# A change to a kernel

A Trainium2 kernel in raw Bass. Each change is traced through the code before it is run; then its result is given, and at the end why.

## The inputs

From the reference program:

~~~python
D_MODEL = 1024
BATCH = 1
SEQ = 512
DEPTH = 2
DEC_BATCH = 8
DEC_SEQ = 1
PAST_LEN = 2048
PAGE_SIZE = 128
N_A_LAYERS = DEPTH // 2
N_B_LAYERS = DEPTH - N_A_LAYERS
GROUP_CH = 16
N_GROUPS = D_MODEL // GROUP_CH
STATE_P = 64
DT_MIN = 0.001
DT_MAX = 0.1
N_HEADS = 16
HEAD_NOPE = 64
HEAD_ROPE = 32
HEAD_V = 64
KV_RANK = 256
Q_RANK = 384
ROPE_BASE = 10000.0
Q_BLOCK = 128
D_FF = 2816
FFN_RES = 0.5
EPS = 1e-6
NEG_BIG = -1e30
kernel_name = "yoco_s5_mla_macaron_step"
~~~

The reference program's inputs, by name, type and shape:

~~~text
x_prompt: float32 [1, 512, 1024]
x_sample: float32 [8, 1, 1024]
state_s5_re: float32 [1, 8, 64, 64]
state_s5_im: float32 [1, 8, 64, 64]
cache_ckv: float32 [160, 128, 256]
cache_kpe: float32 [160, 128, 32]
page_table: int32 [8, 16]
ffn_norm: float32 [2, 2, 1024]
ffn_w_gate: float32 [2, 2, 1024, 2816]
ffn_w_up: float32 [2, 2, 1024, 2816]
ffn_w_down: float32 [2, 2, 2816, 1024]
mix_norm: float32 [2, 1024]
s5_a_re: float32 [1, 64, 64]
s5_a_im: float32 [1, 64, 64]
s5_log_dt: float32 [1, 64]
s5_b_re: float32 [1, 64, 64, 16]
s5_b_im: float32 [1, 64, 64, 16]
s5_c_re: float32 [1, 64, 16, 64]
s5_c_im: float32 [1, 64, 16, 64]
s5_d: float32 [1, 1024]
s5_w_glu_v: float32 [1, 1024, 1024]
s5_w_glu_g: float32 [1, 1024, 1024]
mla_w_dq: float32 [1, 1024, 384]
mla_q_norm: float32 [1, 384]
mla_w_uq: float32 [1, 384, 16, 96]
mla_qn_norm: float32 [1, 64]
mla_qr_norm: float32 [1, 32]
mla_w_o: float32 [1, 1024, 1024]
kv_in_norm: float32 [1024]
kv_w_dkv: float32 [1024, 288]
kv_c_norm: float32 [256]
kv_kpe_norm: float32 [32]
kv_w_uk: float32 [256, 16, 64]
kv_w_uv: float32 [256, 16, 64]
~~~

## The kernel

This version passes the check below. Parts that the changes do not touch are left out, as marked.

~~~python
import math
from contextlib import ExitStack
import numpy as np
import concourse.bass as bass
from concourse import mybir
F32 = mybir.dt.float32
F32R = mybir.dt.float32r
I32 = mybir.dt.int32
ALU = mybir.AluOpType
ACT = mybir.ActivationFunctionType
AX = mybir.AxisListType
P = 128
D = 1024
KD = D // P
SEQ = 512
NB = 8
TOK = SEQ + NB
QTR = TOK // 4
HALF = TOK // 2
FF = 2816
NF = FF // P
HF = NF // 2
EPS = 1e-6
NG = 64
GC = 16
NS = 64
# ... lines 27 to 30 left out
QP = 4
NPAIR = NG // 2
NH = 16
DN = 64
DR = 32
DQ = DN + DR
DV = 64
R = 256
RT = R // P
QR = 384
QT = QR // P
# ... lines 42 to 46 left out
SCALE = float(DQ) ** -0.5
HP = 32
NQ = P // HP
KB = PAST // NQ
# ... lines 51 to 68 stand in the diff
MAGIC = 12582912.0
TWO_PI = (6.28125, 0.0019350051879882812, 3.01991598e-07)
PI_IN = 3.1415925
def constants():
# ... lines 73 to 80 left out
    inv = (np.float32(10000.0) ** (-np.arange(DR // 2, dtype=np.float32) / np.float32(DR // 2))).astype(np.float32)
    pos = np.concatenate([np.arange(SEQ), np.full(NB, PAST)]).astype(np.float32)
    ang = (pos[None, :] * inv[q % (DR // 2)][:, None]).astype(np.float32)
    c[:, C_COS:C_COS + TOK] = np.cos(ang)
    c[:, C_SIN:C_SIN + TOK] = np.sin(ang)
# ... lines 86 to 97 stand in the diff
    def __init__(self):
        self.nk = []
        self.dmas = []
        self.at = {}
    def add(self, name, nk, dmas=1):
        self.at.setdefault(name, len(self.nk))
        self.nk.append(nk)
        self.dmas.append(dmas)
    def arrived(self, n):
        return 16 * sum(self.dmas[m] for m in range(n % 2, n + 1, 2))
def plan():
    s = Slots()
    def ffn(name):
        for _ in range(2 * NF):
            s.add(name, KD)
        for _ in range(2 * KD):
            s.add(name + "d", HF)
    ffn("ffn00")
    for _ in range(2 * KD):
        s.add("glu", KD)
    ffn("ffn01")
    s.add("kv", KD)
    s.add("kv", KD)
    s.add("kv", KD, 4)
# ... lines 122 to 129 stand in the diff
        s.add("wo", KD)
    ffn("ffn11")
    return s
class Chain:
    def __init__(self, eng, sem):
        self.eng, self.sem, self.n = eng, sem, 0
    def __call__(self, ins):
        self.n = self.n + 1
        ins.then_inc(self.sem, 1)
        self.eng.wait_ge(self.sem, self.n)
def yoco_step(nc, inp, out):
    slots = plan()
# ... lines 142 to 144 left out
    with ctx:
        def take(scope, *tensors):
            return [scope.enter_context(nc.sbuf_tensor(*t)) for t in tensors]
        def sem(name):
            return ctx.enter_context(nc.semaphore(name))
# ... lines 150 to 154 left out
        x, sq, ta, tb, cst, gain, cT, kpT, ones, epsc, sd, rstd, rstc, rbc = take(
# ... lines 156 to 159 left out
        raw = take(ctx, *[(f"raw{j}", [P, HF * P], F32) for j in range(2)])
        wh = take(ctx, *[(f"wh{j}", [P, HF * P], F32R) for j in range(2)])
        wl = take(ctx, *[(f"wl{j}", [P, HF * P], F32R) for j in range(2)])
        lpw, fcm, lst, pt = take(ctx, ("lpw", [NG, 2, L, NS], F32), ("fcm", [NG, 2, NS], F32),
                                 ("lst", [P, 2, 4, NPAIR], F32), ("pt", [1, NB * NPG], I32))
        with ExitStack() as s:
            xin, xsin, grow = take(s, ("xin", [P, 4, D], F32), ("xsin", [NB, D], F32),
# ... lines 167 to 169 left out
        with ExitStack() as s:
            u, xs, bz, cz, s0, sn, lpz, fz = take(
# ... lines 172 to 182 left out
        with ExitStack() as s:
            kpad, ckf, kpf, kw, cko, cks = take(s, ("kpad", [P, 35, TOK], F32), ("ckf", [P, RT, TOK], F32),
                                                ("kpf", [P, TOK], F32), ("kw", [P, RT + 1, TOK], F32),
                                                ("cko", [P, 4, R + DR], F32), ("cks", [NB, R + DR], F32))
        with ExitStack() as s:
# ... lines 188 to 201 stand in the diff
                        ("pp", [P, 2, 4, SEQ], F32), ("pT", [P, 2, 10 * P], F32), ("mx", [P, 4], F32),
                        ("nm", [P, 2, 4], F32), ("sm", [P, 2, 4], F32), ("rs", [P, 2, 4], F32))
            with ExitStack() as m:
                uv, cb, kb, cbT, kbT, mb, nmb, lb, pb, pbT, ob, mrow, lrow, grow1, nrow, trow, own_s, own_w = take(
                    m, ("uv", [P, RT, NH * DV], F32), ("cb", [P, 2, NPG, R], F32), ("kb", [P, 2, NPG, DR], F32),
# ... lines 207 to 210 left out
        ps = ctx.enter_context(nc.psum_tensor("ps", [P, 8, 512], F32))
        xsm = tb[:, 0, 0:2 * NPAIR * NB].rearrange("p (r n b) -> p r n b", r=2, n=NPAIR)
        nwt, wsel = (tb[:, i, 0:NB * HP].rearrange("p (b h) -> p b h", b=NB) for i in range(2))
        def prm(j, n=1):
            src, j = (cT[0:NG].rearrange("p r t -> p (r t)"), j) if j < 16 else (kpT[0:NG, :], j - 16)
# ... lines 216 to 221 left out
        ident = cst[:, C_ID:C_ID + P]
        cosT, sinT = cst[:, C_COS:C_COS + TOK], cst[:, C_SIN:C_SIN + TOK]
        w_in = [sem("w_in0"), sem("w_in1")]
        w_hi, w_lo, w_used = sem("w_hi"), sem("w_lo"), sem("w_used")
        x_in = [sem(f"x_in{j}") for j in range(5)]
        c_in, g_in, p_in, g_zero, filled = sem("c_in"), sem("g_in"), sem("p_in"), sem("g_zero"), sem("filled")
        id_in, gf_in, x_free = sem("ident_in"), sem("ffn_gain_in"), sem("x_free")
        g_tr, g_rdy, x_tr, x_upd, sq_rdy, ss_done = (sem(n) for n in ("g_tr", "g_rdy", "x_tr", "x_upd", "sq_rdy", "ss_done"))
        std_rdy, rstd_rdy, rb_rdy = sem("std_rdy"), sem("rstd_rdy"), sem("rb_rdy")
        xn_rdy, xh_rdy, xl_rdy = sem("xn_rdy"), sem("xh_rdy"), sem("xl_rdy")
        f_sig, f_g, f_u, f_t, f_h, f_hi, f_lo, g_sig = (sem(n) for n in ("f_sig", "f_g", "f_u", "f_t", "f_h", "f_hi", "f_lo", "g_sig"))
        m_zero, d_o2, t_in, s_cz, s_ue, s_uz = sem("mla_zero"), sem("dec_o_head"), sem("trig_in"), sem("s5_ct_zero"), sem("s5_u_blocks"), sem("s5_u_zero")
        s_cpi, s_lam = sem("s5_cp_im"), sem("s5_lam_done")
        dch, ach, gch = sem("dch"), sem("ach"), sem("gch")
        pa, pd, pe_p = sem("par_act"), sem("par_dve"), sem("par_pe")
        s_in, s_tr, s_u, s_z, s_be, s_mu, s_e, s_ev, s_bb, s_bp, s_wb, s_x, s_xe = (sem("s5_" + n) for n in (
            "in", "tr", "u", "zero", "be", "mu", "lam", "lam_sb", "bb", "bp", "wb", "x", "x_sb"))
        s_sn, s_cp, s_ctp, s_ct, s_kp, s_k, s_yp, s_y1, s_y2, s_y3, s_y4 = (sem("s5_" + n) for n in (
            "sample", "cp", "ct_ps", "ct", "k_ps", "k", "y_ps", "y", "y_sq", "y_arg", "y_sig"))
# ... lines 241 to 248 stand in the diff
            "k", "k_sb", "v_sb", "qs", "s", "max", "exp", "p", "tr", "tr_a", "tr_d", "o", "oh", "ol", "kpe"))
        d_in, d_kin = [sem("dec_in0"), sem("dec_in1")], [sem("dec_kin0"), sem("dec_kin1")]
        d_uv, d_pt, d_t, d_ta, d_td, d_s, d_m, d_e, d_pt2, d_pe, d_o, d_oe, d_rt, d_w, d_we, d_ws, d_wp, d_l, d_fin, d_of, d_oh, d_ol = (
            sem("dec_" + n) for n in ("uv", "pt", "tr", "tr_a", "tr_d", "s", "max", "exp", "p_tr", "p_sb", "o", "o_sb", "rows",
                                      "logw", "w", "w_norm", "w_ps", "lat_ps", "fin", "of", "oh", "ol"))
        y_tr, y_sb, y_out = sem("y_tr"), sem("y_sb"), sem("y_out")
        UPD = {"load": 0, "ffn00": 8, "glu": 16, "ffn01": 24, "ffn10": 32, "wo": 40, "ffn11": 48}
        SQ = {"load": 0, "ffn00": 8, "glu": 16, "ffn01": 24, "c": 32, "kp": 34, "ffn10": 35, "dq": 43, "wo": 46}
        HID = {"ffn00": 0, "ffn01": NF, "ffn10": 2 * NF, "ffn11": 3 * NF}
        NORM = {"ffn00": 1, "s5": 2, "ffn01": 3, "kv": 4, "ckv": 5, "mla": 6, "dq": 7, "ffn11": 8}
        GEN = {"ffn00": 0, "glu": 8, "ffn01": 16, "kv": 24, "ffn10": 32, "mla": 40, "ffn11": XQ + QT}
# ... lines 260 to 266 left out
        DQ0, UQ0, PR0, WO0 = at["dq"], at["uq"], at["pair"], at["wo"]
        def halves(ap):
            return ap.rearrange("p (h t) -> p h t", h=2)
        def banks(b, rows=P):
            return ps[0:rows, b:b + 2, 0:HALF]
        def pieces(cuts, size=QTR):
            got = []
            for t in range(-(-TOK // size)):
                a, e = t * size, min(t * size + size, TOK)
                for n, (lo, hi) in enumerate(cuts):
                    if max(a, lo) < min(e, hi):
# ... lines 278 to 283 stand in the diff
                         for g in range(first, past)]
                if free is not None:
                    eng.wait_ge(*free)
                for g, page in zip(range(first, past), found):
                    eng.dma_start(cb[:, j, g, :], inp["cache_ckv"][bass.ds(page, 1)].rearrange("a p r -> p (a r)")).then_inc(arrived[j], 16)
                    eng.dma_start(kb[:, j, g, :], inp["cache_kpe"][bass.ds(page, 1)].rearrange("a p r -> p (a r)")).then_inc(arrived[j], 16)
            return pages
        def chunk_scan(own, tt, tmp, lo, hi, done=None):
# ... lines 292 to 314 left out
        def _(sp):
# ... lines 316 to 319 left out
            def load(n, par, src, nk, width=P):
                if not (isinstance(n, int) and n < 2):
                    sp.wait_ge(w_lo, n - 1)
                sp.dma_start(raw[par][:, 0:nk * width].rearrange("p (k m) -> p k m", m=width), src).then_inc(w_in[par], 16)
            def ffn(name):
                b, (l, h) = at[name], LAYER[name]
                par = b % 2
                gate = inp["ffn_w_gate"][l, h].rearrange("(k p) f -> p k f", p=P)
                up = inp["ffn_w_up"][l, h].rearrange("(k p) f -> p k f", p=P)
                down = inp["ffn_w_down"][l, h].rearrange("(k p) f -> p k f", p=P)
# ... lines 330 to 353 left out
            for r, nm_ in enumerate(("re", "im")):
                sp.dma_start(bnat[:, r, :, :], inp[f"s5_b_{nm_}"][0].rearrange("(n h) p c -> (h p) n c", h=2)).then_inc(s_in, 16)
                sp.dma_start(cz[:, r, :, :], inp[f"s5_c_{nm_}"][0].rearrange("(t g) c p -> (g c) t p", g=8)).then_inc(s_in, 16)
# ... lines 357 to 366 left out
            sp.wait_ge(w_lo, KV + 1)
            for j in range(4):
                sp.dma_start(raw[(KV + 2) % 2][:, 0:KD * P].rearrange("p (k r m) -> p k r m", k=KD, r=4)[:, :, j, :],
                             dkv[:, :, R:R + DR]).then_inc(w_in[(KV + 2) % 2], 16)
            ffn("ffn10")
            dq = inp["mla_w_dq"][0].rearrange("(k p) f -> p k f", p=P)
# ... lines 373 to 381 stand in the diff
                n, par = i * 2 + (PR0 + j), (PR0 + j) % 2
                sp.wait_ge(w_lo, n - 1)
                for o, src in ((0, ukd), (RT, uvd)):
                    sp.dma_start(raw[par][:, o * P:(o + RT) * P].rearrange("p (t m) -> p t m", m=P),
# ... lines 386 to 393 stand in the diff
            wo = inp["mla_w_o"][0].rearrange("(k p) f -> p k f", p=P)
            for j in range(2):
                load(WO0 + j, (WO0 + j) % 2, wo[:, :, j * P:j * P + P], KD)
            sp.wait_ge(d_pt, 16)
            pages = page_loader(sp, d_in, 0, SP_PG)
            pages(0, 0, (a_ol, NH // 2))
            pages(1, 1)
            sp.dma_start(uv[:, :, :], uvd).then_inc(d_uv, 16)
# ... lines 402 to 408 left out
            sp.wait_ge(y_sb, KD // 2)
            sp.dma_start(out[0][0].rearrange("(t p) d -> p t d", p=P)[:, :, 0:512], yo[:, :, 0:512]).then_inc(y_out, 16)
# ... lines 411 to 418 left out
        def _(act):
            own = Chain(act, ach)
            run = nc.scalar.activation
            act.dma_start(cst[:, 0:P], inp["consts"][:, 0:P]).then_inc(id_in, 16)
            act.dma_start(cst[:, P:C_COS], inp["consts"][:, P:C_COS]).then_inc(c_in, 16)
            act.dma_start(cst[:, C_ST:C_COLS], inp["consts"][:, C_ST:C_COLS]).then_inc(c_in, 16)
            act.dma_start(cst[0:NG, C_COS:C_COS + D], inp["consts"][0:NG, C_GRP:C_ALL]).then_inc(c_in, 16)
            for r, nm_ in enumerate(("re", "im")):
                act.dma_start(prm(r), inp[f"s5_a_{nm_}"][0]).then_inc(p_in, 16)
            act.dma_start(prm(2)[:, 0:1], inp["s5_log_dt"][0].rearrange("(g a) -> g a", a=1)).then_inc(p_in, 16)
            act.dma_start(pt[:, :], inp["page_table"].rearrange("b (g a) -> a (b g)", a=1)).then_inc(d_pt, 16)
            def hi(n, par_, width=None):
                if isinstance(n, int) and n >= total:
                    return
                size = slots.nk[n] * P if width is None else width
                act.wait_ge(w_in[par_], slots.arrived(n))
                if n >= 2:
                    act.wait_ge(w_used, n - 1)
# ... lines 437 to 442 stand in the diff
                act.wait_ge(w_used, i * step + (n0 - 1))
                run(wh[par_][:, 0:size], raw[par_][:, 0:size], ACT.Copy).then_inc(w_hi, 1)
            def square(tick, par_, src, upd):
                act.wait_ge(upd[0], upd[1])
                if not (isinstance(tick, int) and tick < 2):
                    act.wait_ge(ss_done, tick - 1)
                run(sq[0:src.shape[0], par_, 0:TOK], src, ACT.Square).then_inc(sq_rdy, 1)
            def std(tick, width, n):
                act.wait_ge(ss_done, tick)
                run(sd[:, 0:QTR], ps[:, 4, 0:QTR], ACT.Sqrt, bias=epsc[:, 0:1], scale=1.0 / width).then_inc(std_rdy, 1)
            def high(name, k):
                g = GAIN[name]
                run(xh[:, k, :], x[:, k, :], ACT.Copy, scale=gain[:, g + k:g + k + 1]).then_inc(xh_rdy, 1)
# ... lines 456 to 469 left out
            def ffn(name):
# ... lines 471 to 511 left out
                def updated(d, tick, par_, upd):
# ... lines 513 to 515 left out
                    src = x[:, d, :] if isinstance(d, int) else x[:, bass.ds(d, 1), :].rearrange("p a t -> p (a t)")
# ... lines 517 to 577 left out
            def out_matrices(t):
# ... lines 579 to 581 left out
                src = ps[0:NS, 3:8, :].rearrange("p b (k q h c) -> p (b k) q h c", k=4, q=QP, h=2)
                for h in range(2):
                    rows = slice(NS * h, NS * h + NS)
# ... lines 585 to 627 left out
            act.wait_ge(w_used, KV + 3)
            high("ffn10", KD - 1)
            for k in range(RT + 1):
                act.wait_ge(k_ev, k + 1)
                run(kw[:, k, :], kpf[:, :] if k == RT else ckf[:, k, :], ACT.Square).then_inc(sq_rdy, 1)
            ffn("ffn10")
# ... lines 634 to 674 stand in the diff
            for j in range(4):
                last = run(kk[DN:DQ, j, :], kpT[DN:DQ, 0:SEQ], ACT.Copy)
            last.then_inc(a_kp, 1)
# ... lines 678 to 684 left out
            def softmax(g, j):
                if not (isinstance(g, int) and g < 2):
                    act.wait_ge(a_t, g - 1)
                for n, tiles in enumerate(S_STEPS):
                    act.wait_ge(a_m, g * NSS + n + 1)
                    for t in tiles:
                        b, c = S_AT[t]
                        last = run(pp[:, j, t, 0:P * (t + 1)], ps[:, b, c:c + P * (t + 1)], ACT.Exp,
                                   bias=nm[:, j, t:t + 1], scale=SCALE, accum_out=sm[:, j, t:t + 1])
# ... lines 694 to 751 left out
        def _(dve):
            own = Chain(dve, dch)
            V = nc.vector
            tt, stt, ts, copy = V.tensor_tensor, V.scalar_tensor_tensor, V.tensor_scalar, V.tensor_copy
            def lo(n, par_, width=None):
                if isinstance(n, int) and n >= total:
                    return
                size = slots.nk[n] * P if width is None else width
                dve.wait_ge(w_hi, n + 1)
# ... lines 761 to 766 stand in the diff
                tt(wl[par_][:, 0:size], raw[par_][:, 0:size], wh[par_][:, 0:size], ALU.subtract).then_inc(w_lo, 1)
            def rms(n, dst=rstd, cols=QTR):
                dve.wait_ge(std_rdy, n)
                V.reciprocal(dst[:, 0:cols], sd[:, 0:cols]).then_inc(rstd_rdy, 1)
# ... lines 771 to 774 left out
            def low(name, k, at_):
                g = GAIN[name]
                dve.wait_ge(xh_rdy, at_ + 1)
                stt(xl[:, k, :], x[:, k, :], gain[:, g + k:g + k + 1], xh[:, k, :], ALU.mult, ALU.subtract).then_inc(xl_rdy, 1)
            dve.wait_ge(x_tr, 1)
            own(copy(x[:, :, SEQ:TOK], ps[:, 5, 0:KD * NB].rearrange("p (k b) -> p k b", b=NB)))
            for k in range(KD):
                dve.wait_ge(x_tr, k + 2)
                copy(x[:, k, 0:SEQ], ps[:, (2, 3, 6, 7)[k % 4], :]).then_inc(x_upd, 1)
# ... lines 784 to 907 left out
            for w in range(2):
                for h in range(2):
                    for c, r, sign in ((0, 0, 1.0), (1, 1, 1.0), (2, 1, -1.0), (3, 0, 1.0)):
                        first = (2 * w + r) * NG + h
                        last = ts(lst[NS * h:NS * h + NS, w, c, :], ps[0:NS, 3, first:first + NG - 1:2], sign, None, ALU.mult)
            last.then_inc(pe_p, 1)
            def blocks(t):
                if t >= 2:
                    dve.wait_ge(s_x, t - 1)
                for q in range(QP):
                    rows = slice(32 * q, 32 * q + 32)
# ... lines 919 to 1015 left out
            for k in range(RT):
                dve.wait_ge(w_used, KV + k + 1)
                tt(halves(ckf[:, k, :]), banks(2 * k), halves(rbc[:, :]), ALU.mult).then_inc(k_ev, 1)
# ... lines 1019 to 1021 left out
            dve.wait_ge(w_used, KV + 3)
            tt(halves(kpf[:, :]), banks(4), halves(rbc[:, :]), ALU.mult).then_inc(k_ev, 1)
            ffn("ffn10")
            los(DQ0 + 1)
            rms_row("mla")
            los(DQ0 + 2)
            for k in range(QT - 1):
                dve.wait_ge(w_used, DQ0 + k + 1)
                tt(halves(cqf[:, k, :]), banks(2 * k), halves(rbc[:, :]), ALU.mult)
            los(UQ0, QT * DQ)
# ... lines 1032 to 1038 stand in the diff
                tt(cql[:, k, :], ta[:, k % 2, :], cqh[:, k, :], ALU.subtract).then_inc(xl_rdy, 1)
            for k in range(QT):
                if k >= 2:
                    dve.wait_ge(xl_rdy, XQ + k - 1)
                stt(halves(ta[:, k % 2, :]), halves(cqf[:, k, :]), gain[:, G_Q + k:G_Q + k + 1],
                    banks(6), ALU.mult, ALU.mult).then_inc(xn_rdy, 1)
                if k >= 1:
                    split_q(k - 1)
            split_q(QT - 1)
# ... lines 1048 to 1080 stand in the diff
                    dve.wait_ge(a_o, 2 * i - 2)
                copy(vv[:, j, :, :], ps[:, 7, :].rearrange("p (t m) -> p t m", t=4)).then_inc(a_ve, 1)
            def maximum(g, j):
                if not (isinstance(g, int) and g < 1):
# ... lines 1085 to 1100 left out
                    last = ts(p_, p_, rs[:, j, t:t + 1], None, ALU.mult)
                last.then_inc(a_p, 1)
            def probs(g, j):
                dve.wait_ge(a_t, g + 1)
# ... lines 1105 to 1119 stand in the diff
                        values(i + 1, (i + 1) % 2)
                    if g + 1 < NH:
                        normalise(g + 1, 1 - j)
                    if j == 1:
                        dve.wait_ge(a_oh, i + 1)
                        tt(xl[:, i, 0:SEQ], ps[:, 6, :], xh[:, i, 0:SEQ], ALU.subtract).then_inc(a_ol, 1)
            def turned(b):
                for q in range(1, 9, 2):
                    dve.wait_ge(d_t, b * 9 + (q + 1))
                    copy(cbT[:, q // 4, (q % 4) * 512:(q % 4) * 512 + 512], ps[:, q % 2, :]).then_inc(d_td, 1)
# ... lines 1130 to 1193 left out
        def _(pe):
            mm = nc.tensor.matmul
            def product(n, par_, nk, srcs, bank, width=P, ready=None, first=True, last=True, free=False, each=None):
                h_, l_, k0 = srcs
                pe.wait_ge(w_lo, n + 1)
                for k in range(nk):
                    if ready is not None:
                        pe.wait_ge(ready[0], ready[1] + k + 1)
                    for m, (w, srcs_) in enumerate(((wh, (h_, l_)), (wl, (h_,)))):
                        for half in range(2):
                            for s, src in enumerate(srcs_):
                                got = mm(ps[0:width, bank + half, 0:HALF], w[par_][:, k * width:k * width + width],
                                         src[:, k0 + k, half * HALF:half * HALF + HALF],
                                         start=first and k == 0 and m == 0 and s == 0, stop=last and k == nk - 1 and m == 1)
                    if free and k < nk - 1:
                        got.then_inc(x_free, 1)
                    if each is not None and k < nk - 1:
                        each(k)
                got.then_inc(w_used, 1)
            X = (xh, xl, 0)
            def turn(dst, src, rows=P):
                return nc.tensor.transpose(dst, src, ident[0:rows, 0:rows])
# ... lines 1216 to 1245 left out
            def ffn(name):
                b, F, U, S, G = at[name], HID[name], UPD[name], SQ.get(name), GEN[name]
# ... lines 1248 to 1266 left out
                else:
# ... lines 1268 to 1272 left out
                    else:
                        pe.wait_ge(x_upd, {"ffn01": UPD["glu"], "ffn11": UPD["wo"]}[name] + KD - 1)
                        product(b, b % 2, KD, X, 0, ready=(xl_rdy, G))
                    sums(last, last % 2, False)
                    product(b + 1, 1 - b % 2, KD, X, 2)
                    if name == "ffn00":
                        pe.wait_ge(c_in, 48)
                        pe.wait_ge(g_in, 176)
                        turn(ps[:, 5, 0:G_ROWS], grow[0:G_ROWS, :], G_ROWS).then_inc(g_tr, 1)
                    spread_rms(name, HALVES)
                    hidden(1, b + 2)
                with pe.Fori(1, NF // 2) as i:
                    for j in range(2):
                        hidden(i * 2 + j, i * 4 + (b + 2 * j))
                def down(d, n, j, prev=None):
# ... lines 1288 to 1401 left out
            def turn_out(t):
# ... lines 1403 to 1409 left out
                for k in range(2 * L + 4):
                    j, r = divmod(k, 2)
                    if j == 0:
                        src = cz[:, r, t, :]
                    elif j <= L:
                        src = cp[:, t % 2, r, (j - 1) * NS:j * NS]
                    else:
                        src = bz[:, t, r, :]
# ... lines 1418 to 1476 left out
            product(DQ0 + 1, (DQ0 + 1) % 2, KD, X, 2)
            spread_rms("mla", HALVES)
            product(DQ0 + 2, (DQ0 + 2) % 2, KD, X, 4)
# ... lines 1480 to 1536 stand in the diff
            for r in range(RT):
                mm(ps[0:NB, 3, 0:NB * HP], cT[:, r, SEQ:TOK], qlat[:, r, :, :].rearrange("p b h -> p (b h)"), start=r == 0, stop=False)
            got = mm(ps[0:NB, 3, 0:NB * HP], kpT[0:DR, SEQ:TOK], qpe[0:DR, :, 0, :], start=False, stop=True)
            got.then_inc(l_s, 1)
            terms = ((wh, chh), (wh, chl), (wl, chh))
            def keys(i):
                par_ = (PR0 + i) % 2
                pe.wait_ge(w_lo, PR0 + i + 1)
# ... lines 1545 to 1552 left out
            def values(i):
                par_ = (PR0 + i) % 2
                pe.wait_ge(a_ke, i + 1)
                for t in range(4):
                    for r in range(RT):
                        for m, (w, c) in enumerate(terms):
                            got = mm(ps[:, 7, t * P:t * P + P], c[:, r, t * P:t * P + P], w[par_][:, (RT + r) * P:(RT + r) * P + P],
                                     start=r == 0 and m == 0, stop=r == RT - 1 and m == 2, skip_group_check=True)
# ... lines 1561 to 1567 stand in the diff
                    pe.wait_ge(l_rdy, 1)
                for n, tiles in enumerate(S_STEPS):
                    if g >= 1:
# ... lines 1571 to 1609 left out
            def turned(b):
# ... lines 1611 to 1613 left out
                for q in range(9):
# ... lines 1615 to 1617 left out
                    for s in range(4):
                        if q < 8:
                            src = cb[:, j, 4 * (q % 4) + s, (q // 4) * P:(q // 4) * P + P]
                        else:
                            src = kb[:, j, 4 * s:4 * s + 4, :].rearrange("p g e -> p (g e)")
# ... lines 1623 to 1686 left out
        def _(pool):
            own = Chain(pool, gch)
            G = nc.gpsimd
            G.memset(grow[:, :], 0.0).then_inc(g_zero, 1)
            G.memset(ones[:, :], 1.0).then_inc(filled, 1)
            G.memset(epsc[:, :], EPS).then_inc(filled, 1)
            pool.wait_ge(g_zero, 1)
            rows = [(0, 32, inp["ffn_norm"].rearrange("l s (k p) -> (l s k) p", p=P)),
                    (32, 16, inp["mix_norm"].rearrange("l (k p) -> (l k) p", p=P)),
                    (G_KV, 8, inp["kv_in_norm"].rearrange("(k p) -> k p", p=P)),
                    (G_Q, QT, inp["mla_q_norm"][0].rearrange("(k p) -> k p", p=P)),
                    (G_C, RT, inp["kv_c_norm"].rearrange("(k p) -> k p", p=P)),
# ... lines 1699 to 1707 stand in the diff
            pool.wait_ge(pa, 2)
            pool.wait_ge(pd, 2)
            own(T(lpw[:, 0, 0, :], prm(5), prm(19), ALU.mult))
# ... lines 1711 to 1737 left out
            for r in range(2):
                for h in range(2):
                    rows = slice(NS * h, NS * h + NS)
# ... lines 1741 to 1772 left out
            G.memset(bt[:, :, :, :], 0.0).then_inc(s_cz, 1)
            for t in range(KD):
# ... lines 1775 to 1778 left out
                for i in range(2):
                    last = G.tensor_tensor(tmp[:, i], lam[:, i], cz[:, i, t:t + 1, :].to_broadcast([P, L, NS]), ALU.mult)
                own(last)
                last = G.tensor_tensor(cp[:, t % 2, 0, :], cpt[:, 0, :], cpt[:, 1, :], ALU.subtract)
# ... lines 1783 to 1786 left out
            pool.dma_start(out[7][0].rearrange("(t p) r -> p t r", p=P), cko[:, :, R:R + DR]).then_inc(k_out, 16)
            pool.dma_start(out[8][:, 0, :], cks[:, 0:R]).then_inc(k_out, 16)
            pool.dma_start(out[9][:, 0, :], cks[:, R:R + DR]).then_inc(k_out, 16)
# ... lines 1790 to 1801 stand in the diff
            with_pages(1, 1)
            with pool.Fori(1, NB // 2) as i:
                for j in range(2):
# ... lines 1805 to 1812 left out
def kernel(**inputs):
# ... lines 1814 to 1818 left out
    inp = {name: nc.dram_tensor(name, a.shape, mybir.dt.from_np(a.dtype), kind="ExternalInput").ap()
# ... lines 1820 to 1824 left out
~~~

## The check

Each version is built for the chip and then run in the instruction-level simulator with its race detector on. The run must end, and the outputs must be finite and agree with the reference within bounds. A version can fail by a data race, a semaphore race, a deadlock, NaN or inf, wrong values, a read of memory that it has not written, or a refusal by the build. The simulator fills memory that was never written with NaN and refuses most reads of bytes that still belong to an earlier tile.

## Change 1, to the kernel above

~~~diff
--- before.py
+++ after.py
@@ -51,18 +51,21 @@
 NEG = -1e30
 G_FFN = [[0, 8], [16, 24]]
 G_MIX = [32, 40]
-G_KV, G_Q, G_C, G_D, G_QH, G_KPE, G_ROWS = 48, 56, 59, 61, 69, 70, 71
+G_KV, G_Q, G_C, G_D, G_QN, G_QR, G_KPE, G_ROWS = 48, 56, 59, 61, 69, 70, 71, 72
 C_ID, C_MASK, C_ROT, C_BD = 0, 128, 256, 384
 C_COS, C_SIN = 512, 512 + TOK
 C_ST = C_SIN + TOK
 C_PAR = C_ST + 64
 C_IND = C_PAR + 2
-C_S32 = C_IND + HP
+C_INR = C_IND + HP + 2 * (NH // 2 - 1)
+C_S32 = C_INR + HP + 4 * (NH // 4 - 1)
 C_E4 = C_S32 + HP
-C_COLS = C_E4 + 2 * NQ
+C_COLS = C_E4 + NQ
 C_GRP, C_ALL = C_COLS, C_COLS + D
 S_AT = [(0, 0), (0, P), (1, 0), (2, 0)]
 S_STEPS = [(3,), (2,), (1, 0)]
+NQT = 3 * NH // 4
+Q_ORDER = [NH // 2 + g for g in range(NH // 4)] + list(range(NH // 2))
 NSS = len(S_STEPS)
 XQ = 48
 INV2PI = 1.0 / (2.0 * math.pi)
@@ -86,12 +89,13 @@
     c[:, C_ST:C_ST + 64] = (q[:, None] % 64) == np.arange(64)[None, :]
     for h in range(2):
         c[:, C_PAR + h] = (q // GC) % 2 == h
-    c[:DN, C_IND:C_IND + HP // 2] = 1.0 / DN
-    c[DN:DQ, C_IND + HP // 2:C_IND + HP] = 1.0 / DR
+    for h in range(2):
+        c[:, C_IND + NH - 2 + h] = (q // DN == h) / DN
+    for h in range(4):
+        c[:, C_INR + 2 * NH - 4 + h] = (q // DR == h) / DR
     c[:, C_S32:C_S32 + HP] = q[:, None] % HP == np.arange(HP)[None, :]
     for j in range(NQ):
         c[HP * j, C_E4 + j] = 1.0
-        c[HP * j + HP // 2, C_E4 + NQ + j] = 1.0
     c[:NG, C_GRP:C_ALL] = np.arange(NG)[:, None] == np.arange(D)[None, :] // GC
     return c
 class Slots:
@@ -122,8 +126,8 @@
     ffn("ffn10")
     for _ in range(QT):
         s.add("dq", KD)
-    for _ in range(NH):
-        s.add("uq", QT)
+    for _ in range(NH // 4):
+        s.add("uq", 3 * QT)
     for _ in range(NH // 2):
         s.add("pair", 2 * RT, 2)
     for _ in range(KD):
@@ -188,14 +192,12 @@
             qlat, qpe, snew = take(s, ("qlat", [P, RT, NB, HP], F32), ("qpe", [P, NB, 4, HP], F32),
                                    ("snew", [NB, NB, HP], F32))
             with ExitStack() as m:
-                qq, chh, chl = take(m, ("qq", [DQ, NH, TOK], F32), ("chh", [P, RT, TOK], F32R),
+                qq, chh, chl = take(m, ("qq", [P, NQT, TOK], F32), ("chh", [P, RT, TOK], F32R),
                                     ("chl", [P, RT, TOK], F32R))
                 with ExitStack() as a:
-                    cqf, cqh, cql, qf, qsq = take(
+                    cqf, cqh, cql, qsq, uk, ukT = take(
                         a, ("cqf", [P, QT, TOK], F32), ("cqh", [P, QT, TOK], F32R), ("cql", [P, QT, TOK], F32R),
-                        ("qf", [DQ, 2, TOK], F32), ("qsq", [DQ, 2, TOK], F32))
-                with ExitStack() as a:
-                    uk, ukT = take(a, ("uk", [P, RT, NH * DN], F32), ("ukT", [DN, NH, RT, P], F32))
+                        ("qsq", [P, 2, TOK], F32), ("uk", [P, RT, NH * DN], F32), ("ukT", [P, NH // 2, RT, P], F32))
                 with ExitStack() as a:
                     qs, kk, vv, pp, pT, mx, nm, sm, rs = take(
                         a, ("qs", [DQ, 2, SEQ], F32), ("kk", [DQ, 4, SEQ], F32), ("vv", [P, 2, 4, P], F32),
@@ -241,8 +243,8 @@
         s_fp, s_fe, s_fo = sem("s5_fin_ps"), sem("s5_fin"), sem("s5_fin_out")
         k_ev, k_n, k_rot, k_rdy, k_ch, k_cl, k_op, k_oe, k_out = (sem("kv_" + n) for n in (
             "copied", "norm", "rot", "rdy", "hi", "lo", "out_ps", "out_sb", "out"))
-        q_c, q_ev, q_ss, q_sd, q_rs, q_rb, q_n, q_rot, q_rdy = (sem("q_" + n) for n in (
-            "down", "copied", "ss", "std", "rstd", "rb", "norm", "rot", "rdy"))
+        q_c, q_p, q_ev, q_ss, q_sd, q_rs, q_rb, q_n, q_rot, q_rdy, a_qd = (sem("q_" + n) for n in (
+            "down", "tile", "copied", "ss", "std", "rstd", "rb", "norm", "rot", "rdy", "att_dve"))
         l_in, l_tr, l_ev, l_q, l_qe, l_pe, l_s, l_rdy = (sem("lat_" + n) for n in (
             "in", "tr", "ev", "q", "q_sb", "qpe", "snew", "rdy"))
         a_k, a_ke, a_ve, a_qs, a_s, a_m, a_e, a_p, a_t, a_te, a_to, a_o, a_oh, a_ol, a_kp = (sem("att_" + n) for n in (
@@ -278,6 +280,15 @@
                         got.append((t, max(a, lo), min(e, hi), n, max(a, lo) - lo))
             return got
         HALVES, SPLIT = pieces([(0, HALF), (HALF, TOK)]), pieces([(0, SEQ), (SEQ, TOK)])
+        def query_cols(par):
+            def part(first, width, at_):
+                def of_(buf, as_read=False):
+                    rows = buf[par][:, 0:QT * 4 * DQ].rearrange("p (k m) -> p k m", k=QT)
+                    if as_read:
+                        return rows.rearrange("p k (h d) -> p k h d", d=DQ)[:, :, :, first:first + width]
+                    return rows[:, :, at_:at_ + 4 * width].rearrange("p k (h d) -> p k h d", d=width)
+                return of_
+            return part(0, DN, 0), part(DN, DR, 4 * DN)
         def page_loader(eng, arrived, first, past):
             def pages(b, j, free=None):
                 found = [eng.value_load(pt[0:1, bass.ds(b * NPG + g, 1)], min_val=0, max_val=NPOOL - 1)
@@ -373,9 +384,12 @@
             for j in range(QT):
                 load(DQ0 + j, (DQ0 + j) % 2, dq[:, :, j * P:j * P + P], KD)
             uq = inp["mla_w_uq"][0].rearrange("(k p) h d -> p k (h d)", p=P)
-            with sp.Fori(0, NH // 2) as i:
-                for j in range(2):
-                    load(i * 2 + (UQ0 + j), (UQ0 + j) % 2, uq[:, :, bass.ds((i * 2 + j) * DQ, DQ)], QT, DQ)
+            for j in range(2):
+                load(UQ0 + j, (UQ0 + j) % 2, uq[:, :, j * 4 * DQ:(j + 1) * 4 * DQ], QT, 4 * DQ)
+            sp.wait_ge(w_used, DQ0)
+            sp.dma_start(uk[:, :, :], inp["kv_w_uk"].rearrange("(t p) h d -> p t (h d)", p=P)).then_inc(l_in, 16)
+            for j in range(2, NH // 4):
+                load(UQ0 + j, (UQ0 + j) % 2, uq[:, :, j * 4 * DQ:(j + 1) * 4 * DQ], QT, 4 * DQ)
             ukd = inp["kv_w_uk"].rearrange("(t p) h d -> p t (h d)", p=P)
             uvd = inp["kv_w_uv"].rearrange("(t p) h d -> p t (h d)", p=P)
             def load_pair(i, j):
@@ -386,8 +400,6 @@
                                  src[:, :, bass.ds((i * 2 + j) * P, P)]).then_inc(w_in[par], 16)
             load_pair(0, 0)
             load_pair(0, 1)
-            sp.wait_ge(q_rdy, NH)
-            sp.dma_start(uk[:, :, :], ukd).then_inc(l_in, 16)
             with sp.Fori(1, NH // 4) as i:
                 for j in range(2):
                     load_pair(i, j)
@@ -437,6 +449,12 @@
                 run(wh[par_][:, 0:size], raw[par_][:, 0:size], ACT.Copy).then_inc(w_hi, 1)
             def his(n, width=None):
                 hi(n, n % 2, width)
+            def his_q(n):
+                act.wait_ge(w_in[n % 2], slots.arrived(n))
+                act.wait_ge(w_used, n - 1)
+                for part in query_cols(n % 2):
+                    last = run(part(wh), part(raw, True), ACT.Copy)
+                last.then_inc(w_hi, 1)
             def hi_loop(n0, i, step, size):
                 par_ = n0 % 2
                 act.wait_ge(w_in[par_], i * (8 * step) + slots.arrived(n0))
@@ -634,41 +652,41 @@
             his(DQ0 + 1)
             std(SQ["ffn10"] + KD, D, 5)
             his(DQ0 + 2)
-            his(UQ0, QT * DQ)
+            his_q(UQ0)
             for k in range(QT):
                 square(SQ["dq"] + k, (SQ["dq"] + k) % 2, cqf[:, k, :], (q_c, 1))
             std(SQ["dq"] + QT, QR, 5)
-            his(UQ0 + 1, QT * DQ)
+            his_q(UQ0 + 1)
             for k in range(QT):
                 act.wait_ge(xn_rdy, XN["dq"] + k + 1)
                 run(cqh[:, k, :], ta[:, k % 2, :], ACT.Copy).then_inc(xh_rdy, 1)
             for k in range(RT):
                 run(chh[:, k, :], cT[:, k, :], ACT.Copy).then_inc(k_ch, 1)
-            def query_a(h, j):
-                act.wait_ge(w_used, UQ0 + h + 1)
-                if not (isinstance(h, int) and h < 2):
-                    act.wait_ge(q_n, h - 1)
-                run(halves(qf[:, j, :]), banks(2 * j, DQ), ACT.Copy)
-                run(qsq[:, j, 0:TOK].rearrange("p (h t) -> p h t", h=2), banks(2 * j, DQ), ACT.Square).then_inc(q_ev, 1)
-            def query_b(h, j):
-                act.wait_ge(q_ss, h + 1)
-                if not (isinstance(h, int) and h < 1):
-                    act.wait_ge(q_rs, h)
-                run(sd[:, 0:QTR], ps[:, 4, 0:QTR], ACT.Sqrt, bias=epsc[:, 0:1]).then_inc(q_sd, 1)
-            for h in range(NH):
-                query_a(h, h % 2)
-                if h + 2 <= NH - 1:
-                    his(UQ0 + h + 2, QT * DQ)
-                elif h + 2 == NH:
+            for i in range(NQT):
+                g, m = divmod(i, 3)
+                if m == 2:
+                    act.wait_ge(w_used, UQ0 + g + 1)
+                else:
+                    act.wait_ge(q_p, 2 * g + m + 1)
+                if i >= 2:
+                    act.wait_ge(q_ss, i - 1)
+                tile = NH // 2 + g if m == 2 else 2 * g + m
+                run(halves(qq[:, tile, :]), banks(2 * (i % 2)), ACT.Copy)
+                run(halves(qsq[:, i % 2, :]), banks(2 * (i % 2)), ACT.Square).then_inc(q_ev, 1)
+                if m == 2 and g + 2 < NH // 4:
+                    his_q(UQ0 + g + 2)
+                elif m == 2 and g + 2 == NH // 4:
                     his(PR0)
-                query_b(h, h % 2)
-            for h in range(NH):
-                act.wait_ge(l_tr, h + 1)
-                run(ukT[:, h, :, :], ps[0:DN, h % 2, 0:RT * P].rearrange("p (t m) -> p t m", t=RT), ACT.Copy).then_inc(l_ev, 1)
+            act.wait_ge(q_ss, NQT)
+            run(sd[:, 0:QTR], ps[:, 4, 0:QTR], ACT.Sqrt, bias=epsc[:, 0:1]).then_inc(q_sd, 1)
+            for i in range(NH // 2):
+                act.wait_ge(l_tr, i + 1)
+                run(ukT[:, i, :, :], ps[:, i % 2, 0:RT * P].rearrange("p (t m) -> p t m", t=RT), ACT.Copy).then_inc(l_ev, 1)
             act.wait_ge(l_q, 1)
             act.wait_ge(m_zero, 1)
-            for r in range(RT):
-                last = run(qlat[:, r, :, 0:NH], ps[:, 2, r * NH * NB:(r + 1) * NH * NB].rearrange("p (h b) -> p b h", h=NH), ACT.Copy)
+            for h in range(2):
+                for r in range(RT):
+                    last = run(qlat[:, r, :, h:NH:2], ps[:, 2 + h, r * NH // 2 * NB:(r + 1) * NH // 2 * NB].rearrange("p (i b) -> p b i", b=NB), ACT.Copy)
             last.then_inc(l_qe, 1)
             act.wait_ge(l_s, 1)
             run(snew[:, :, :], ps[0:NB, 3, 0:NB * HP].rearrange("p (b h) -> p b h", b=NB), ACT.Copy).then_inc(l_rdy, 1)
@@ -761,6 +779,11 @@
                 tt(wl[par_][:, 0:size], raw[par_][:, 0:size], wh[par_][:, 0:size], ALU.subtract).then_inc(w_lo, 1)
             def los(n, width=None):
                 lo(n, n % 2, width)
+            def los_q(n):
+                dve.wait_ge(w_hi, n + 1)
+                for part in query_cols(n % 2):
+                    last = tt(part(wl), part(raw, True), part(wh), ALU.subtract)
+                last.then_inc(w_lo, 1)
             def lo_loop(n0, i, step, size):
                 par_ = n0 % 2
                 dve.wait_ge(w_hi, i * step + (n0 + 1))
@@ -1032,7 +1055,7 @@
             dve.wait_ge(w_used, UQ0)
             tt(halves(cqf[:, QT - 1, :]), banks(2 * QT - 2), halves(rbc[:, :]), ALU.mult).then_inc(q_c, 1)
             rms(NORM["dq"])
-            los(UQ0 + 1, QT * DQ)
+            los_q(UQ0 + 1)
             dve.wait_ge(rb_rdy, NORM["dq"])
             def split_q(k):
                 dve.wait_ge(xh_rdy, XQ + k + 1)
@@ -1048,33 +1071,39 @@
             for k in range(RT):
                 dve.wait_ge(k_ch, k + 1)
                 tt(chl[:, k, :], cT[:, k, :], chh[:, k, :], ALU.subtract).then_inc(k_cl, 1)
-            def rope(h):
-                rows = slice(DN, DQ)
-                dve.wait_ge(q_rdy, h) if h else dve.wait_ge(xl_rdy, XQ + QT)
-                dve.wait_ge(q_n, h + 1)
-                tt(ta[rows, 0, :], qq[rows, h, :], cosT[rows], ALU.mult)
-                dve.wait_ge(q_rot, h + 1)
-                tt(tb[rows, 0, 0:SEQ], sinT[rows, 0:SEQ], ps[rows, 5, 0:SEQ], ALU.mult)
-                own(tt(tb[rows, 0, SEQ:TOK], sinT[rows, SEQ:TOK], ps[rows, 4, QTR:QTR + NB], ALU.mult))
-                tt(qq[rows, h, :], ta[rows, 0, :], tb[rows, 0, :], ALU.add).then_inc(q_rdy, 1)
-            for h in range(NH):
-                j = h % 2
-                if h + 2 < NH:
-                    los(UQ0 + h + 2, QT * DQ)
-                elif h + 2 == NH:
+            for g in range(NH // 4):
+                if g + 2 < NH // 4:
+                    los_q(UQ0 + g + 2)
+                elif g + 2 == NH // 4:
                     los(PR0)
-                dve.wait_ge(q_sd, h + 1)
-                V.reciprocal(rstc[:, 0:QTR], sd[:, 0:QTR]).then_inc(q_rs, 1)
-                if h >= 1:
-                    rope(h - 1)
-                dve.wait_ge(q_rb, h + 1)
-                stt(halves(qq[:, h, :]), halves(qf[:, j, :]), gain[0:DQ, G_QH:G_QH + 1], banks(6, DQ), ALU.mult, ALU.mult).then_inc(q_n, 1)
-            rope(NH - 1)
+            dve.wait_ge(q_sd, 1)
+            V.reciprocal(rstc[:, 0:QTR], sd[:, 0:QTR]).then_inc(q_rs, 1)
+            def rope(n):
+                tile = Q_ORDER[n]
+                dve.wait_ge(q_n, n + 1)
+                if n >= 1:
+                    dve.wait_ge(q_rdy, n)
+                tt(ta[:, 0, :], qq[:, tile, :], cosT, ALU.mult)
+                dve.wait_ge(q_rot, n + 1)
+                own(tt(halves(tb[:, 0, :]), halves(sinT), banks(2 * (n % 2)), ALU.mult))
+                tt(qq[:, tile, :], ta[:, 0, :], tb[:, 0, :], ALU.add).then_inc(q_rdy, 1)
+            for n, tile in enumerate(Q_ORDER):
+                dve.wait_ge(q_rb, n + 1)
+                gq = G_QR if n < NH // 4 else G_QN
+                stt(halves(qq[:, tile, :]), halves(qq[:, tile, :]), gain[:, gq:gq + 1], banks(4 + 2 * (n % 2)), ALU.mult, ALU.mult).then_inc(q_n, 1)
+                if 1 <= n <= NH // 4:
+                    rope(n - 1)
             dve.wait_ge(m_zero, 1)
-            dve.wait_ge(q_rdy, NH)
+            dve.wait_ge(q_rdy, NH // 4)
             for k in range(4):
-                last = copy(qpe[DR * k:DR * k + DR, :, k, 0:NH], qq[DN:DQ, :, SEQ:TOK].rearrange("p h b -> p b h"))
+                for h in range(4):
+                    last = copy(qpe[DR * k:DR * k + DR, :, k, h:NH:4], qq[DR * h:DR * h + DR, NH // 2:NQT, SEQ:TOK].rearrange("p g b -> p b g"))
             last.then_inc(l_pe, 1)
+            def query_rows(g):
+                if g % 2:
+                    copy(qs[0:DN, g % 2, :], qq[DN:P, g // 2, 0:SEQ])
+                last = copy(qs[DN:DQ, g % 2, :], qq[DR * (g % 4):DR * (g % 4) + DR, NH // 2 + g // 4, 0:SEQ])
+                last.then_inc(a_qd, 1)
             def values(i, j):
                 dve.wait_ge(w_used, i + (PR0 + 1))
                 if not (isinstance(i, int) and i < 2):
@@ -1105,15 +1134,22 @@
                 if not (isinstance(g, int) and g < 2):
                     dve.wait_ge(a_o, g - 1)
                 copy(pT[:, j, 512:1024], ps[:, 4, :]).then_inc(a_to, 1)
+            dve.wait_ge(l_s, 1)
+            dve.wait_ge(q_n, NQT)
+            query_rows(0)
+            query_rows(1)
             values(0, 0)
             los(PR0 + 1)
             maximum(0, 0)
+            query_rows(2)
             normalise(0, 0)
             for i in range(NH // 2):
                 for j in range(2):
                     g = 2 * i + j
                     if g + 1 < NH:
                         maximum(g + 1, 1 - j)
+                    if g + 3 < NH:
+                        query_rows(g + 3)
                     probs(g, j)
                     if j == 1 and i + 1 < NH // 2:
                         los(PR0 + i + 2)
@@ -1480,57 +1516,73 @@
             for k in range(QT):
                 sums(SQ["dq"] + k, (SQ["dq"] + k) % 2, k == 0)
             spread_rms("dq", HALVES)
-            def query(h):
-                if h >= 2:
-                    pe.wait_ge(q_ev, h - 1)
-                product(UQ0 + h, (UQ0 + h) % 2, QT, (cqh, cql, 0), 2 * (h % 2), DQ, (xl_rdy, XQ) if h == 0 else None)
-            def rotated(h):
-                pe.wait_ge(q_n, h + 1)
-                if h >= 1:
-                    pe.wait_ge(q_rdy, h)
-                rows = slice(DN, DQ)
-                rot = cst[rows, C_ROT + DN:C_ROT + DQ]
-                mm(ps[rows, 5, 0:SEQ], rot, qq[rows, h, 0:SEQ], start=True, stop=True, skip_group_check=True)
-                pe.wait_ge(q_sd, min(h + 2, NH))
-                mm(ps[rows, 4, QTR:QTR + NB], rot, qq[rows, h, SEQ:TOK], start=True, stop=True, skip_group_check=True).then_inc(q_rot, 1)
+            def query(i):
+                g, m = divmod(i, 3)
+                n = UQ0 + g
+                if m == 0:
+                    pe.wait_ge(w_lo, n + 1)
+                if i >= 2:
+                    pe.wait_ge(q_ev, i - 1)
+                for k in range(QT):
+                    if i == 0:
+                        pe.wait_ge(xl_rdy, XQ + k + 1)
+                    for o, (w, srcs) in enumerate(((wh, (cqh, cql)), (wl, (cqh,)))):
+                        cols = w[n % 2][:, k * 4 * DQ + m * P:k * 4 * DQ + m * P + P]
+                        for half in range(2):
+                            for s, src in enumerate(srcs):
+                                got = mm(ps[:, 2 * (i % 2) + half, 0:HALF], cols, src[:, k, half * HALF:half * HALF + HALF],
+                                         start=k == 0 and o == 0 and s == 0, stop=k == QT - 1 and o == 1)
+                got.then_inc(w_used if m == 2 else q_p, 1)
+            def mean_squares(i):
+                g, m = divmod(i, 3)
+                at_ = C_INR + 4 * (NH // 4 - 1 - g) if m == 2 else C_IND + 2 * (NH // 2 - 1 - 2 * g - m)
+                pe.wait_ge(q_ev, i + 1)
+                for t in range(NQ):
+                    got = mm(ps[HP * t:HP * t + HP, 4, 0:QTR], cst[:, at_:at_ + HP], qsq[:, i % 2, t * QTR:t * QTR + QTR],
+                             start=i == 0, stop=i == NQT - 1, skip_group_check=True)
+                got.then_inc(q_ss, 1)
             query(0)
-            for h in range(NH):
-                if h + 1 < NH:
-                    query(h + 1)
-                pe.wait_ge(q_ev, h + 1)
-                if h >= 1:
-                    pe.wait_ge(q_sd, h)
-                if h >= 2:
-                    pe.wait_ge(q_rdy, h - 1)
-                for t in range(NQ):
-                    got = mm(ps[HP * t:HP * t + HP, 4, 0:QTR], cst[0:DQ, C_IND:C_IND + HP], qsq[0:DQ, h % 2, t * QTR:t * QTR + QTR],
-                             start=True, stop=True, skip_group_check=True)
-                got.then_inc(q_ss, 1)
-                if h >= 1:
-                    rotated(h - 1)
-                pe.wait_ge(q_rs, h + 1)
-                if h >= 1:
-                    pe.wait_ge(q_n, h)
-                for t, a, e, n, c in HALVES:
-                    for f, rows in enumerate((slice(0, DN), slice(DN, DQ))):
-                        pick = cst[:, C_E4 + NQ * f + t:C_E4 + NQ * f + t + 1]
-                        got = mm(ps[rows, 6 + n, c:c + e - a], pick.to_broadcast([P, rows.stop - rows.start]),
-                                 rstc[:, a - t * QTR:e - t * QTR], start=True, stop=True, skip_group_check=True)
+            for i in range(NQT):
+                if i + 1 < NQT:
+                    query(i + 1)
+                mean_squares(i)
+            pe.wait_ge(l_in, 16)
+            for i in range(NH // 2):
+                if i >= 2:
+                    pe.wait_ge(l_ev, i - 1)
+                for r in range(RT):
+                    got = turn(ps[:, i % 2, r * P:r * P + P], uk[:, r, i * P:i * P + P])
+                got.then_inc(l_tr, 1)
+            pe.wait_ge(l_ev, NH // 2)
+            def rotated(n):
+                pe.wait_ge(q_n, n + 1)
+                if n >= 2:
+                    pe.wait_ge(q_rdy, n - 1)
+                for half in range(2):
+                    got = mm(ps[:, 2 * (n % 2) + half, 0:HALF], cst[:, C_ROT:C_ROT + P], qq[:, Q_ORDER[n], half * HALF:half * HALF + HALF],
+                             start=True, stop=True)
+                got.then_inc(q_rot, 1)
+            pe.wait_ge(q_rs, 1)
+            for n, tile in enumerate(Q_ORDER):
+                if n >= 2:
+                    pe.wait_ge(q_n, n - 1)
+                s0, w = (NH + 4 * n, DR) if n < NH // 4 else (2 * tile, DN)
+                for t, a, e, half, c in HALVES:
+                    for h in range(P // w):
+                        pick = ident[:, HP * t + s0 + h:HP * t + s0 + h + 1].to_broadcast([P, w])
+                        got = mm(ps[w * h:w * h + w, 4 + 2 * (n % 2) + half, c:c + e - a], pick, rstc[:, a - t * QTR:e - t * QTR],
+                                 start=True, stop=True, skip_group_check=True)
                 got.then_inc(q_rb, 1)
-            rotated(NH - 1)
-            pe.wait_ge(l_in, 16)
-            for h in range(NH):
-                if h >= 2:
-                    pe.wait_ge(l_ev, h - 1)
-                for r in range(RT):
-                    got = turn(ps[0:DN, h % 2, r * P:r * P + P], uk[:, r, h * DN:h * DN + DN])
-                got.then_inc(l_tr, 1)
-            pe.wait_ge(l_ev, NH)
-            pe.wait_ge(q_rdy, NH)
+                if 1 <= n <= NH // 4:
+                    rotated(n - 1)
+            pe.wait_ge(q_n, NQT)
+            pe.wait_ge(q_rdy, NH // 4)
             for r in range(RT):
-                for h in range(NH):
-                    c = (r * NH + h) * NB
-                    got = mm(ps[:, 2, c:c + NB], ukT[:, h, r, :], qq[0:DN, h, SEQ:TOK], start=True, stop=True, skip_group_check=True)
+                for i in range(NH // 2):
+                    c = (r * (NH // 2) + i) * NB
+                    for h in range(2):
+                        got = mm(ps[:, 2 + h, c:c + NB], ukT[DN * h:DN * h + DN, i, r, :], qq[DN * h:DN * h + DN, i, SEQ:TOK],
+                                 start=True, stop=True, skip_group_check=True)
             got.then_inc(l_q, 1)
             pe.wait_ge(l_qe, 1)
             pe.wait_ge(l_pe, 1)
@@ -1561,7 +1613,8 @@
                 got.then_inc(w_used, 1)
             def scores(g):
                 i, j = divmod(g, 2)
-                pe.wait_ge(a_qs, g + 1)
+                pe.wait_ge(a_qs, g // 2 + 1)
+                pe.wait_ge(a_qd, g + 1)
                 pe.wait_ge(a_ke, i + 1)
                 if g == 0:
                     pe.wait_ge(a_kp, 1)
@@ -1699,9 +1752,10 @@
                     (G_D, KD, inp["s5_d"][0].rearrange("(k p) -> k p", p=P))]
             for r0, n, src in rows:
                 pool.dma_start(grow[r0:r0 + n, :], src).then_inc(g_in if r0 else gf_in, 16)
-            pool.dma_start(grow[G_QH:G_QH + 1, 0:DN], inp["mla_qn_norm"]).then_inc(g_in, 16)
-            pool.dma_start(grow[G_QH:G_QH + 1, DN:DQ], inp["mla_qr_norm"]).then_inc(g_in, 16)
+            for j in range(2):
+                pool.dma_start(grow[G_QN:G_QN + 1, j * DN:j * DN + DN], inp["mla_qn_norm"]).then_inc(g_in, 16)
             for j in range(4):
+                pool.dma_start(grow[G_QR:G_QR + 1, j * DR:j * DR + DR], inp["mla_qr_norm"]).then_inc(g_in, 16)
                 pool.dma_start(grow[G_KPE:G_KPE + 1, j * DR:j * DR + DR],
                               inp["kv_kpe_norm"].rearrange("(a p) -> a p", a=1)).then_inc(g_in, 16)
             T = G.tensor_tensor
@@ -1790,12 +1844,12 @@
             pool.wait_ge(x_upd, UPD["ffn10"] + KD)
             G.memset(qlat[:, :, :, :], 0.0)
             G.memset(qpe[:, :, :, :], 0.0).then_inc(m_zero, 1)
-            pool.wait_ge(q_rdy, NH)
+            pool.wait_ge(q_n, NQT)
             pool.wait_ge(l_s, 1)
-            for g in range(NH):
+            for g in range(0, NH, 2):
                 if g >= 2:
                     pool.wait_ge(a_s, (g - 1) * NSS)
-                G.tensor_copy(qs[:, g % 2, :], qq[:, g, 0:SEQ]).then_inc(a_qs, 1)
+                G.tensor_copy(qs[0:DN, 0, :], qq[0:DN, g // 2, 0:SEQ]).then_inc(a_qs, 1)
             pool.wait_ge(d_pt, 16)
             with_pages = page_loader(pool, d_kin, SP_PG, NPG)
             with_pages(0, 0, (a_ol, NH // 2))
~~~

### Trace

1. Hunks in order.
 - Constants: `G_QH` becomes `G_QN, G_QR`, `G_ROWS` goes from 71 to 72, and `C_INR`, `NQT` = 12 and `Q_ORDER` = [8..11, 0..7] are new.
 - Indicator columns are rebuilt.
 - `plan()`: 4 `uq` loads with nk = 9 replace 16 with nk = 3.
 - Buffers: `qq` [P,12,TOK]; `qf` is gone; `uk`, `ukT` join the projection scope.
 - Semaphores `q_p`, `a_qd` are new, and `query_cols` is a new permuted view.
 - SP: wide `uq` loads and an earlier `uk` load.
 - ACT: `his_q`, tile evacuation, one square root, `ukT`, `qlat`.
 - DVE: `los_q`, one reciprocal, `rope` by tile, `qpe`, `query_rows`.
 - PE: `query`, `mean_squares`, paired transposes, `rotated`, broadcasts, latent products, `scores` waits.
 - Pool: gain-row DMAs, a new `qs` copy loop.

2. Indicator columns. For nope tile 2g+m the window starts at `C_IND + 2 * (7 - tile)`. The ones sit at `C_IND + 14 + h`, so they land at window row 2·tile+h, rows 0 to 15. For rope, the start `C_INR + 12 - 4g` against `C_INR + 28 + h` gives row 16+4g+h. The picks use `s0` = 16+4n for rope (tile 8+n) and 2·tile for nope, so the rows agree. Widths: 32+14 = 46 and 32+12 = 44 hold every window.

3. Space. `qq` falls from 33280 to 24960 bytes. The projection scope is 18720+4160+8192+8192 = 39264 bytes, while the attention scope beside it holds over 43000. `cst` grows by 54 columns, 216 bytes, in all phases. The total cannot be formed from what is printed. Raw weights need 1152 columns of 1408, so they fit.

4. SP order. `load(UQ0 + 2)` waits `w_lo` UQ0+1, which is the lo of UQ0. `uk` waits `w_used` DQ0, the end of ffn10. Neither waits on something issued later by SP. No cycle here.

5. High parts. `his_q(UQ0)` writes `wh[par]` as, for each k, 256 nope columns (four heads) and then 128 rope columns, 1152 in all. `query_cols` reads `raw` as k, head, 96. So `wh` is permuted relative to `raw`, and its low part must be made with the same view.

6. Does each low part use that view? The diff changes the UQ0+1 call to `los_q(UQ0 + 1)`, and the loop issues `los_q(UQ0 + g + 2)` for g = 0, 1. The call for UQ0 itself stands in the printed kernel just before that hunk, as `los(UQ0, QT * DQ)`, and no hunk touches it. It runs `tt(wl[par_][:, 0:size], raw[par_][:, 0:size], wh[par_][:, 0:size], ALU.subtract)` with size = 3·96 = 288.
 - Columns 0 to 95 are head 0 nope then rope in `raw`, but head 0 nope then head 1 nope in `wh`. From column 64 the difference is between unrelated weights, so it is of full weight size.
 - Columns 288 to 1151 of `wl` keep an earlier slot's low parts. They are initialised memory, so no NaN.
 - `query(0..2)` multiplies all of `w[n % 2]` for `wl` with `cqh`. The queries of heads 0 to 3 are wrong by much more than rounding. This is a certain wrong-value fault, late in the kernel.

7. Projection banks. `query(i)` writes banks 0,1 or 2,3. For i = 2, `q_ev` 1 orders it behind ACT's Copy and Square. `mean_squares` accumulates in bank 4 with `start=i == 0`, each t in its own quadrant. ACT releases it with `q_ss` 12 and then reads. `qsq` slot reuse waits `q_ss` i-1. The `q_p` counts (two per g, m = 0 and 1) match 2g+m+1.

8. Transposes and ropes. After `q_ev` 12, banks 0,1 are free; `l_ev` 8 frees them before `rotated(0)`. At n = 0 broadcasts write banks 4,5 after `q_rs` 1, behind ACT's read of bank 4. At n = 1 PE issues `q_rb` 2 and then `rotated(0)`, needing `q_n` 1. DVE produces `q_n` 2 and then `rope(0)`, needing `q_rot` 1. At n = 4, `rotated(3)` waits `q_rdy` 2. There is no cycle. The latent products in banks 2,3 wait `q_rdy` 4, and `l_qe` precedes the snew write to bank 3.

9. Query slots. `query_rows(2)` overwrites slot 0 after `maximum(0)`, which follows the scores of 0; its wait lines are left out, but DVE must have read those scores. A middle trip at g = 5 writes query 8 into slot 0 after `maximum(6)`. Pool at g = 2 waits `a_s` 3, the end of scores(0). PE's two waits, `a_qs` g//2+1 and `a_qd` g+1, cover both writers. Copies start at partitions 0, 32, 64 or 96, and each takes one SBUF input.

10. Gain-row DMAs. Before: `g_in` is raised by five entries of `rows` (32, `G_KV`, `G_Q`, `G_C`, `G_D`), two for `G_QH` and four for `G_KPE`, so 11·16 = 176. After: five, two for `G_QN`, four for `G_QR` and four for `G_KPE`, so 15·16 = 240. Is the waiter raised?

11. In PE's ffn00 branch, `pe.wait_ge(g_in, 176)` stands unchanged, followed by `turn(ps[:, 5, 0:G_ROWS], grow[0:G_ROWS, :], G_ROWS)`, which reads all 72 rows. Fifteen DMAs are issued back to back from Pool, with no wait between them. The Trainium skill's page "DMA: Bandwidth & Descriptors" says engines finish independently, and increments of DMAs in flight on one semaphore can fill each other's count. So 176 can be reached by different subsets of the 240, and four DMAs' worth of data may still be landing. The printed `c_in` 48 wait covers constants only, not `grow`. Rows such as `G_KPE` may still be the memset's zero. The wait is ambiguous first, and the transpose then races the DMA writes. No printed line closes either.

12. Forecast. Two uncorrected places remain: the `g_in` count and the UQ0 low part. The first is met in ffn00, long before the query projection, and an order-based detector should see it whatever the timing: a wait for 176 among 240 unordered increments. Its consequence, the unordered read of `grow`, is a data race at the next instruction, so that is the nearest alternative. If neither were flagged, the `los(UQ0, QT * DQ)` fault should still give wrong attention values. The expected first failure is the semaphore race.

Verdict before the run: it fails with a semaphore race (chance of passing: 2 in 100).

### Result

The version failed with a semaphore race.

~~~text
SemaphoreRace: PE (I-5496) waits for semaphore $111 g_in >= 176, which can be met by Pool (I-15005) (incremented it to 16), Pool (I-15006) (incremented it to 32), Pool (I-15007) (incremented it to 48), Pool (I-15008) (incremented it to 64), Pool (I-15009) (incremented it to 80), Pool (I-15010) (incremented it to 96), Pool (I-15011) (incremented it to 112), Pool (I-15012) (incremented it to 128), Pool (I-15013) (incremented it to 144), Pool (I-15014) (incremented it to 160), Pool (I-15015) (incremented it to 176) and also by Pool (I-15009) (incremented it to 80), Pool (I-15010) (incremented it to 96), Pool (I-15011) (incremented it to 112), Pool (I-15012) (incremented it to 128), Pool (I-15013) (incremented it to 144), Pool (I-15014) (incremented it to 160), Pool (I-15015) (incremented it to 176), Pool (I-15016) (incremented it to 192), Pool (I-15017) (incremented it to 208), Pool (I-1501
~~~

## Trying a fix

Steps 10 and 11 found it: the message's `g_in >= 176` is PE's wait (I-5496) before `turn`, and increments to 192 and 208 follow before it is cut. It must count all fifteen DMAs, 240. Step 6's `los(UQ0, QT * DQ)` needs `los_q(UQ0)`.

~~~diff
--- before.py
+++ after.py
@@ -1052,5 +1052,5 @@
                 dve.wait_ge(w_used, DQ0 + k + 1)
                 tt(halves(cqf[:, k, :]), banks(2 * k), halves(rbc[:, :]), ALU.mult)
-            los(UQ0, QT * DQ)
+            los_q(UQ0)
             dve.wait_ge(w_used, UQ0)
             tt(halves(cqf[:, QT - 1, :]), banks(2 * QT - 2), halves(rbc[:, :]), ALU.mult).then_inc(q_c, 1)
@@ -1314,5 +1314,5 @@
                     if name == "ffn00":
                         pe.wait_ge(c_in, 48)
-                        pe.wait_ge(g_in, 176)
+                        pe.wait_ge(g_in, 240)
                         turn(ps[:, 5, 0:G_ROWS], grow[0:G_ROWS, :], G_ROWS).then_inc(g_tr, 1)
                     spread_rms(name, HALVES)
~~~

Waiting for 240 requires every one of the fifteen gain-row DMAs, so no other subset satisfies it and all rows of `grow` have landed. `los_q(UQ0)` gives the first low part the same 1152 permuted columns as its high part and raises `w_lo` once, as before. The main remaining risk is a race over `uk`, now loaded after `w_used` reaches `DQ0` into space that earlier scopes used, whose last users are partly left out. The run should probably pass. Chance of passing: 84 in 100.

The patched version passed the check.

The pass bears out that both hunks together satisfy the check. The patched version was not run on a chip. The patch cures the fault: `turn` now follows all fifteen loads, and the first low part uses the permuted view. It gives up no part of the change. Neither hunk was tested alone, so the pass does not show that `los_q(UQ0)` was needed. The risk over `uk`, which rested on left-out lines, raised no failure. Rows 0 to 31 of `grow` are loaded by a sixteenth DMA that increments `gf_in`, and no wait on `gf_in` is printed.

## Why change 1 failed

Increments of DMAs in flight on one semaphore can stand in for one another, so only the full count shows that all the data landed. The race message bears this out, and the Trainium skill's page "DMA: Bandwidth & Descriptors" supports it. Before the change the wait equalled the whole total, so no subset could meet it.

A second rule is read from the code, since no run showed its breach: a high part and its low part must take the same columns of `raw`.

A chip can be harmed by the short wait, since the transpose may read gain rows that still hold the memset's zeros. This was not run on a chip.

The trace in hindsight. The forecast before the change was run was right. Steps 10 and 11 decided it, and the message confirms the substitution of later increments for earlier ones. Step 6 named a second fault, in columns 64 to 287 of the 1152 and in the stale columns from 288 on. The patched version replaces that call with `los_q(UQ0)`, so it does not have that fault; wrong values from it alone were not run. Step 7 has one false wording: ACT does not release bank 4 with `q_ss` 12; PE raises `q_ss`, and ACT waits for 12 before it reads. Step 9 rested on a guess about `maximum(0)`, whose wait is left out, and step 3 formed no full space total; the pass of the patched version, with the same buffers and query copies, settles both for the check only.

To carry over. When a change adds DMAs that increment a shared semaphore, recount all its increments and compare the total with every wait meant to cover them, including waits in code the diff does not touch.
